# A change to a kernel

A Trainium2 kernel in raw Bass. Each change is traced through the code before it is run; then its result is given, and at the end why.

## The inputs

From the reference program:

~~~python
D_MODEL = 1024
BATCH = 1
SEQ = 256
DEPTH = 1
CHUNK = 64
MIX_WIDTH = D_MODEL
POOL_WIDTH = MIX_WIDTH // 2
POOL_WINDOWS = (2, 4, 8, 16)
POOL_GROUP = POOL_WIDTH // len(POOL_WINDOWS)
ATTN_HEADS = 8
HEAD_DIM = (MIX_WIDTH - POOL_WIDTH) // ATTN_HEADS
ATTN_WIDTH = ATTN_HEADS * HEAD_DIM
IDX_HEADS = 8
IDX_DIM = 64
TOPK_MAX = 256
Q_BLOCK = 128
ROPE_THETA = 10000.0
MEM_TOKENS = 256
MEM_HEADS = 4
MEM_HEAD_DIM = 128
MEM_WIDTH = MEM_HEADS * MEM_HEAD_DIM
N_GROUPS = 4
EXPERTS_PER_GROUP = 8
EXPERT_FF = 256
TOP_K_EXPERTS = 2
EPS = 1e-6
OFF_POOL = 0
OFF_Q = OFF_POOL + POOL_WIDTH
OFF_K = OFF_Q + ATTN_WIDTH
OFF_V = OFF_K + ATTN_WIDTH
OFF_QI = OFF_V + ATTN_WIDTH
OFF_KI = OFF_QI + IDX_HEADS * IDX_DIM
OFF_WI = OFF_KI + IDX_DIM
IN_COLS = OFF_WI + IDX_HEADS
GRID_W = 64
NA_HEADS = 8
NA_HEAD_DIM = 64
NA_WIN_ROWS_MAX = 8
NA_WIN_COLS = 16
NA_WIDTH = NA_HEADS * NA_HEAD_DIM
MLA_HEADS = 8
MLA_Q_RANK = 256
MLA_KV_RANK = 128
MLA_NOPE_DIM = 64
MLA_ROPE_DIM = 32
def setup_inputs(seed=0):
    out = dict(first_inputs(seed))
    for name, value in second_inputs(seed + 1).items():
        if name != "x":
            out[name + "_2"] = value
    return out
def setup_inputs(seed=0):
    import zlib
    import numpy as np
    out = dict(_drawn_inputs(seed))
    spreads = {}
    factors = {'q_norm': 8.0,
     'k_norm': 3.815,
     'xattn_norm': 6.514,
     'mem_norm': 8.0,
     'xattn_q_norm': 8.0,
     'xattn_k_norm': 4.551,
     'router_group_b': 40.747,
     'router_expert_b': 27.76,
     'g_norm1_2': 8.0,
     'g_na_q_2': 8.0,
     'g_na_k_2': 8.0,
     'na_rpb_2': 44.965,
     'g_q_lat_2': 8.0,
     'w_uq_2': 4.668,
     'g_kv_lat_2': 8.0,
     'g_mla_q_2': 8.0,
     'g_mla_k_2': 8.0,
     'ffn_norm': 7.555,
     'g_norm2_2': 8.0,
     'w_router_2': 4.473,
     'e_bias_2': 8.0,
     'w_exp_gate_2': 4.5,
     'w_exp_up_2': 4.215,
     'w_exp_down_2': 4.182,
     'w_sh_gate_2': 3.987,
     'w_sh_up_2': 3.697,
     'w_sh_down_2': 3.718}
    for name, (base, spread) in spreads.items():
        noise = np.random.default_rng([zlib.crc32(name.encode()), seed]).standard_normal(out[name].shape)
        drawn = base * np.exp(spread * noise) if base else spread * noise
        out[name] = __import__('jax').numpy.asarray(drawn.astype(out[name].dtype))
    for name, factor in factors.items():
        out[name] = (out[name] * factor).astype(out[name].dtype)
    return out
~~~

## The kernel

This version passes the check below. Parts that the changes do not touch are left out, as marked.

~~~python
from contextlib import ExitStack
import numpy as np
import concourse.bass as bass
from concourse import mybir
F32 = mybir.dt.float32
I32 = mybir.dt.int32
U32 = mybir.dt.uint32
ALU = mybir.AluOpType
ACT = mybir.ActivationFunctionType
X = mybir.AxisListType.X
P = 128
D = 1024
KD = D // P
S = 256
TT = S // P
EPS = 1e-6
HEADS = 8
# ... lines 18 to 21 left out
E2, G2, EPG2 = 64, 8, 8
# ... lines 23 to 35 left out
SLAB = 32
EXPERTS = {1: E1, 2: E2}
WHOLE = 64
QUADS = {1: (E1 + (S * TAKES[1] - E1) // SLAB + 3) // 4, 2: E2 // 4}
TILES = {1: QUADS[1] + 1, 2: WHOLE + QUADS[2] + 1}
# ... lines 41 to 95 left out
    A, V = "act", "dve"
# ... lines 97 to 170 left out
def build_program(nc, A, out, dbg=None):
    groups, jobs = plan_groups(), plan_jobs()
    group_at, reads_before = {}, {}
    for seg, listed in enumerate(groups):
# ... lines 175 to 177 left out
        for n, (key, reader) in enumerate(listed):
# ... lines 179 to 181 left out
    for seg, listed in enumerate(jobs):
# ... lines 183 to 187 left out
    with ctx:
        def sb(name, shape, dt=F32):
            return ctx.enter_context(nc.sbuf_tensor(name, shape, dt))[:]
        sems = {}
        def E(name):
            if name not in sems:
                sems[name] = ctx.enter_context(nc.semaphore(name))
            return sems[name]
# ... lines 196 to 199 left out
        Z = wring[:, 12288:12288 + 2 * Z2].rearrange("p (t n) -> p t n", t=2)
        qT = sb("qT", [P, 8, S])
        kT = sb("kT", [P, 8, S])
        qiT = sb("qiT", [P, 4, S])
        kiT = sb("kiT", [P, S])
        PR = sb("PR", [P, 2, HEADS, S])
        PT = sb("PT", [P, 16, P])
        yn = sb("yn", [P, 2, 512])
        yT = sb("yT", [P, 8, S])
        kmT_vm = sb("kmT_vm", [P, 8, S])
        bias = wring[:, 20288:20288 + 2 * HEADS * S].rearrange("p (t h s) -> p t h s", t=2, h=HEADS)
        quad_w = wring[:].rearrange("p (g j n) -> p g j n", g=3, j=4)
        gateB = sb("gateB", [P, 2, D])
        tmp = sb("tmp", [P, 2, D])
        ident = sb("ident", [P, P])
# ... lines 215 to 237 left out
        item_base = sb("item_base", [1, P + 1], I32)
        pairs_n = sb("pairs_n", [1, 2], I32)
        bank = ctx.enter_context(nc.psum_tensor("bank", [P, 8, 512], F32))[:]
# ... lines 241 to 245 left out
        tri, iota, tok_id, order = lists[:, 0:P], lists[:, P:2 * P], lists[:, 2 * P:2 * P + 2], lists[:, 2 * P + 2:]
# ... lines 247 to 251 left out
        PTf = PT[:].rearrange("p a b -> p (a b)")
# ... lines 253 to 256 left out
        shared = hT.rearrange("p a s -> p (a s)").rearrange("p (t d) -> p t d", t=2)
# ... lines 258 to 268 left out
        ysq = yTf[:, 1024:2048].rearrange("p (h n) -> p h n", h=2)
        silq, hidq = PTf[:, 1536:1792], PTf[:, 1792:2048]
# ... lines 271 to 278 stand in the diff
        mixT = PT[:].rearrange("p a b -> p (a b)")[:, 0:1024].rearrange("p (g s) -> p g s", g=4)
        poolw = PT[:].rearrange("p a b -> p (a b)")[:, 1024:1536].rearrange("p (g s) -> p g s", g=4)
        work = yn[:, :, 0:256]
        score = yn[:, :, 256:512]
        mb = PTf[:, 1536:2048].rearrange("p (t s) -> p t s", t=2)
# ... lines 284 to 286 left out
        kvm = kmT_vm[:].rearrange("p a s -> p (a s)").rearrange("p (t n) -> p t n", t=2)
# ... lines 288 to 296 left out
        def copied(engine, key):
            engine.wait_ge(E(f"bank_read_{group_at[key][3]}"), group_at[key][4])
# ... lines 299 to 335 left out
        def _(sp):
# ... lines 337 to 360 left out
            sp.dma_start(bass.AP(rpb_copies.tensor, 0, [[RPB + 1, 64], [1, RPB]]),
                         bass.AP(A["na_rpb_2"].tensor, 0, [[0, 64], [1, RPB]])).then_inc(E("rpb_copied"), 16)
            sp.dma_start(rw1[:, :, 0:4], A["router_group_w"][0].rearrange("(k p) n -> p k n", p=P)).then_inc(E("router_loaded"), 16)
            sp.dma_start(rw1[:, :, 4:36], A["router_expert_w"][0].rearrange("(k p) n -> p k n", p=P)).then_inc(E("router_loaded"), 16)
            def load_lane(n, g, j, e):
                sp.dma_start(quad_w[:, g, j, :], A[f"w{n}_pack"][bass.ds(e, 1), :, 2048 * g:2048 * (g + 1)].rearrange("o p n -> p (o n)"))\
                    .then_inc(E(f"moe{n}_quad_loaded{g}"), 16)
            def items():
                sp.wait_ge(E("moe2_experts_listed"), 1)
                pairs = pair_count(sp)
                def load_pair(i, again):
                    for s in range(2):
                        k = i * 2 + s
                        if again:
                            sp.wait_ge(E("moe2_gate_up_made"), k)
                            sp.wait_ge(E("moe2_experts_listed"), 1)
                        elif s == 1:
                            sp.wait_ge(E("moe2_first_rows_asked"), 1)
                            sp.wait_ge(E("moe2_experts_listed"), 1)
                        e = sp.value_load(item_expert[0:1, bass.ds(k, 1)], min_val=0, max_val=E2 - 1)
# ... lines 381 to 387 stand in the diff
                sp.wait_ge(E("bank_filled"), last_use("shdown"))
                sp.wait_ge(E("moe2_experts_listed"), 1)
# ... lines 390 to 395 stand in the diff
            def first_quad():
                sp.wait_ge(E("bank_filled"), last_use("wq"))
                for j in range(4):
                    load_lane(1, 0, j, j)
                sp.wait_ge(E("ada_steps_made"), ADA_GROUPS * ADA_STEPS - ADA_BUFFERS)
                sp.wait_ge(E("bank_filled"), group_at["mem.p.1.1"][2])
# ... lines 402 to 404 left out
                for j in range(4):
                    load_lane(1, 2, j, j)
                sp.wait_ge(E("xn_ready"), 6)
                sp.dma_start(xn_dram[1].rearrange("(t p) d -> p t d", p=P), tmp[:]).then_inc(E("xn_stored1"), 16)
# ... lines 409 to 429 stand in the diff
                with sp.Fori(3, quads_n) as i:
                    sp.wait_ge(E("moe1_experts_listed"), 1)
                    experts = [sp.value_load(item_expert[0:1, bass.ds(i * 4 + j, 1)], min_val=0, max_val=E1 - 1) for j in range(4)]
                    for g in range(3):
                        load_part(g, i, experts)
                return quads_n
# ... lines 436 to 456 stand in the diff
                    half = 64 * (r % 2)
                    for h in range(HEADS):
                        src = bass.AP(rpb_copies.tensor, h * 465 + (7 - r) * 31 + 15,
                                      [[RPB, 64], [31, 4], [1, 64]])
                        dst = bias[half:half + 64, r // 2, h, :].rearrange("p (a b) -> p a b", a=4)
                        sp.dma_start(dst, src).then_inc(E("bias_loaded"), 16)
            first_quad()
            quads_n = later_quads()
            for n, job in enumerate(jobs[1]):
                if n == 0:
                    sp.wait_ge(E("moe1_quad_gate_up_half"), quads_n)
                elif n == 2:
                    sp.wait_ge(E("moe1_quad_gate_up_made"), quads_n)
                load_job(job[0])
                if n == 2:
                    sp.wait_ge(E("moe1_quad_down_made"), quads_n)
                    neighbour_bias()
                if n >= len(jobs[1]) - 8:
                    a = n - (len(jobs[1]) - 8)
                    blocks = WHOLE // 8
                    sp.dma_start(y_dram[8 * a * P:(8 * a + blocks) * P].rearrange("(b p) d -> p b d", p=P),
                                 gateB[:, 1:2, :].broadcast_to([P, blocks, D])).then_inc(E("y_filled"), 16)
            sp.wait_ge(E("xn_ready"), 10)
            sp.dma_start(xn_dram[2].rearrange("(t p) d -> p t d", p=P), tmp[:]).then_inc(E("xn_stored2"), 16)
            assert loaded_value("shgu")[0] == 0 and loaded_value("shdown")[0] == 1 and loaded_value("route2")[0] == 2
            sp.wait_ge(E("bank_filled"), last_use("route2"))
# ... lines 483 to 491 stand in the diff
            nc.gpsimd.memset(ones[:], 1.0).then_inc(E("ones_ready"), 1)
            nc.gpsimd.memset(ident[:], 0.0).then_inc(E("ident_zero"), 1)
            pool.wait_ge(E("ident_zero"), 1)
            nc.gpsimd.affine_select(out=ident[:], in_=ident[:], compare_op=ALU.not_equal, fill=1.0, base=0,
# ... lines 496 to 503 left out
            for q in range(ADA_GROUPS * ADA_STEPS):
# ... lines 505 to 507 left out
                elif q == 2:
                    pool.wait_ge(E("bank_filled"), group_at["dsa.o.1"][2])
# ... lines 510 to 545 left out
            def quad_gathers(n, pairs):
# ... lines 547 to 553 left out
                def gather(q, taken, count):
                    pool.tensor_copy(token_now[:, 0:1], token_list[:, bass.ds(q + first, 1)]).then_inc(E(taken), 1)
                    pool.wait_ge(E(listed), 1)
                    pool.wait_ge(E(taken), count)
                    pool.indirect_dma_start(xq, None, xn_dram[n], bass.IndirectOffsetOnAxis(ap=token_now[:, 0:1], axis=0))\
                        .then_inc(E(f"moe{n}_quad_rows_fetched"), 16)
                if n == 2:
                    pool.wait_ge(E("moe2_rows_fetched0"), pairs * 16 + 16)
                    pool.sem_inc(E("moe2_items_ended"), 1)
                gather(0, f"moe{n}_quad_first_tokens", 1)
                if n == 1:
                    pool.wait_ge(E("moe1_quads_listed"), 1)
                    quads_n = quad_count(pool, n)
                else:
                    pool.wait_ge(E("moe2_result_stored0"), pairs * 16 + 16)
                    pool.wait_ge(E("moe2_result_stored1"), pairs * 16 + 16)
                    pool.sem_inc(E("moe2_items_ended"), 1)
# ... lines 571 to 574 left out
                with pool.Fori(2 * n - 1, quads_n + 1) as i:
# ... lines 576 to 578 left out
            pairs = gathers()
            quad_gathers(2, pairs)
        GAINS = 16 * (len(ROWS) + 3)
# ... lines 582 to 590 stand in the diff
                return bank[:, n % BANKS[seg], :]
            def closed(ins):
                made[0] += 1
                ins.then_inc(E("bank_filled"), 1)
            def linear(key, job, lhs, t, c0=0, n=None):
                b = opened(key)
# ... lines 597 to 601 left out
                for k in range(nk):
                    mm = nc.tensor.matmul(b[:, 0:n], lhs(k, t), w[:, k, c0:c0 + n], start=(k == 0), stop=(k == nk - 1))
# ... lines 604 to 606 left out
            def turn(key, pieces, rows_=P):
                b = opened(key)
                for j, piece in enumerate(pieces):
                    m = piece.shape[-1]
                    tr = nc.tensor.transpose(b[0:m, j * P:(j + 1) * P], piece, ident[:])
                closed(tr)
            def turn_half_x(name, src, ready, value, t):
                pe.wait_ge(E(ready), value)
                for half in range(2):
                    turn(f"{name}.{2 * t + half}", [src[:, t, (4 * half + j) * P:(4 * half + j + 1) * P] for j in range(4)])
            def turn_x(name, src, ready, before):
# ... lines 618 to 628 stand in the diff
                pieces = prob_pieces(heads, nk)
                pe.wait_ge(E("probs_made"), attend_value(name, t))
                for i in range(len(pieces) // 4):
                    turn(f"{name}.p.{t}.{i}", [PR[:, t, h, kt * P:(kt + 1) * P] for h, kt in pieces[4 * i:4 * i + 4]])
            def outputs(name, t, v, heads, dv, nk):
                pieces = prob_pieces(heads, nk)
                copied(pe, f"{name}.p.{t}.{len(pieces) // 4 - 1}")
                b = opened(f"{name}.o.{t}")
                for n, (h, kt) in enumerate(pieces):
                    mm = nc.tensor.matmul(b[:, h * dv:(h + 1) * dv], PT[:, n, :], v(h, kt),
# ... lines 639 to 643 left out
            def pair(src):
                return lambda h, t: src[64 * (h % 2):64 * (h % 2) + 64, h // 2, t * P:(t + 1) * P]
# ... lines 646 to 685 left out
            def gates_listed():
# ... lines 687 to 689 left out
                for q, (t, k) in enumerate(pieces):
                    mm = nc.tensor.matmul(b[:, 0:QUADS[2] + 1], onehot_slot[:, t, k, :], onehot_quad[:, t, k, :],
                                          start=(q == 0), stop=(q == len(pieces) - 1))
                closed(mm)
            def shares_listed():
                pe.wait_ge(E("moe1_routed"), route_value(1, "shares"))
                pieces = [(t, k) for t in range(2) for k in range(TAKES[1])]
                for q, (t, k) in enumerate(pieces):
                    mm = nc.tensor.matmul(bank[:, 7, 0:TILES[1]], quad_slot[:, t, k, :], quad_item[:, 1, t, k, :],
                                          start=(q == 0), stop=(q == len(pieces) - 1))
                mm.then_inc(E("moe1_shares_made"), 1)
            def quads(n, pairs):
                lane = [slice(SLAB * j, SLAB * (j + 1)) for j in range(4)]
                def turn_rows(fetched):
                    pe.wait_ge(E(f"moe{n}_quad_rows_fetched"), fetched)
                    for k in range(KD):
                        tr = nc.tensor.transpose(bank[:, 1 + k // 4, (k % 4) * P:(k % 4 + 1) * P], xq[:, k * P:(k + 1) * P], ident[:])
                    tr.then_inc(E(f"moe{n}_quad_rows_turned"), 1)
                def quad(i, first):
                    second = n == 1 and not first and isinstance(i, int)
                    pe.wait_ge(E(f"moe{n}_quad_rows_copied"), i)
                    for g in range(2):
                        if g == 0 and second:
# ... lines 713 to 723 stand in the diff
                    pe.wait_ge(E(f"moe{n}_quad_result_copied"), i)
                    turn_rows(i * 16 + 16)
# ... lines 726 to 750 stand in the diff
                turn_rows(16)
                quad(1, True)
# ... lines 753 to 755 left out
                quads_n = quad_count(pe, n)
                with pe.Fori(3 if n == 1 else 2, quads_n + 1) as i:
                    quad(i, False)
            def items():
                pe.wait_ge(E("moe2_listed"), 1)
                pairs = pair_count(pe)
                def turn_rows(slot, fetched):
                    pe.wait_ge(E(f"moe2_rows_fetched{slot}"), fetched)
                    for k in range(KD):
                        tr = nc.tensor.transpose(bank[:, 6 + k // 4, (k % 4) * P:(k % 4 + 1) * P], xg[:, slot, k * P:(k + 1) * P], ident[:])
                    tr.then_inc(E("moe2_rows_turned"), 1)
                turn_rows(0, 16)
                with pe.Fori(0, pairs) as i:
                    for s in range(2):
# ... lines 770 to 776 left out
                        mm.then_inc(E("moe2_gate_up_made"), 1)
# ... lines 778 to 795 left out
            def ada_steps(count):
                for q in range(ada_made[0], ada_made[0] + count):
# ... lines 798 to 804 left out
                    for j in range(4):
                        if k < KD:
                            mm = nc.tensor.matmul(bank[lane[j], 7, :], silc[:, k:k + 1].broadcast_to([P, SLAB]), w[:, 512 * j:512 * (j + 1)],
                                                  start=(k == 0), stop=False)
                        else:
                            mm = nc.tensor.matmul(bank[lane[j], 7, :], ones[0:1, 0:SLAB], w[0:1, 512 * j:512 * (j + 1)],
                                                  start=False, stop=True)
                    mm.then_inc(E("ada_steps_made"), 1)
                ada_made[0] += count
# ... lines 814 to 816 left out
            def gate_spread(i):
                g, j = ((1, 0), (1, 1), (2, 2), (2, 3))[i]
                b = opened(f"gate.{i}")
                closed(nc.tensor.matmul(b, ident[:, SLAB * j:SLAB * j + 1].broadcast_to([P, P]), mod_rows[g], start=True, stop=True))
            def z_columns(c, t):
# ... lines 822 to 833 stand in the diff
            def dsa_v(h, kt):
                return Z[:, kt, V0 + h * HD:V0 + (h + 1) * HD]
# ... lines 836 to 1037 left out
        def _(act):
# ... lines 1039 to 1070 left out
            def modulated(key, gain, shift, t):
                b = arrived(key)
                for k in range(4):
                    ins = nc.scalar.activation(hT[:, k, t * P:(t + 1) * P], b[:, k * P:(k + 1) * P], ACT.Identity,
                                               bias=shift[:, k:k + 1], scale=gain[:, k:k + 1])
                drained(ins)
# ... lines 1077 to 1080 left out
            def exponentials(name, t, heads, nk):
                act.wait_ge(E("scored"), attend_value(name, t))
                for h in range(heads):
                    ins = nc.scalar.activation(PR[:, t, h, 0:nk], PR[:, t, h, 0:nk], ACT.Exp, bias=st[:, 400 + 8 * t + h:401 + 8 * t + h],
                                               accum_out=st[:, 416 + 8 * t + h:417 + 8 * t + h])
                ins.then_inc(E("probs_made"), 1)
            def probs_turned(name, t, heads, nk):
                if t == 1:
                    act.wait_ge(E("bank_filled"), group_at[f"{name}.o.0"][2])
                for i in range(heads * (nk // P) // 4):
# ... lines 1091 to 1093 left out
            def items():
                act.wait_ge(E("moe2_listed"), 1)
# ... lines 1096 to 1102 stand in the diff
                    ins.then_inc(E("moe2_result_copied"), 1)
                    act.wait_ge(E("moe2_result_copied"), j + 2)
                    act.dma_start(y_dram[bass.ds(j * P, P)], ysb[:, slot, :]).then_inc(E(f"moe2_result_stored{slot}"), 16)
                with act.Fori(0, pairs) as i:
                    for s in range(2):
                        j = i * 2 + s
                        act.wait_ge(E("moe2_gate_up_made"), j + 2)
                        nc.scalar.activation(sil[:, s, :], bank[:, 2, 0:FF], ACT.Silu).then_inc(E("moe2_silu_made"), 1)
                        results(j, s, i * 16 + 16)
            def quads(n):
                act.wait_ge(E(f"moe{n}_quads_listed"), 1)
                quads_n = quad_count(act, n)
                with act.Fori(1, quads_n + 1) as i:
# ... lines 1116 to 1126 stand in the diff
            def z_columns(c, t):
                c0, w = Z_CHUNKS[c]
                copy(f"z.{c}.{t}", Z[:, t, c0:c0 + w])
            def index_scores(t):
                nk = (t + 1) * P
                for i, hs in enumerate(score_heads(HEADS, nk, True)):
                    copy(f"idx.{2 * t + i}", relu[t][:, hs[0]:hs[-1] + 1:2, 0:nk], lambda b: flat(b, len(hs), nk), ACT.Relu)
            def mod_row(g):
                act.wait_ge(E("ada_steps_made"), ADA_STEPS * (g + 1))
                nc.scalar.activation(mod_rows[g], bank[:, 7, :], ACT.Copy).then_inc(E("mod_rows_made"), 1)
# ... lines 1137 to 1277 left out
        def _(dve):
            V = nc.vector
            chain = [0]
            def link(ins):
                chain[0] += 1
                ins.then_inc(E("dve_step"), 1)
                dve.wait_ge(E("dve_step"), chain[0])
            def signal(name):
                dve.sem_inc(E(name), 1)
# ... lines 1287 to 1566 left out
            def quad_tokens(item, slot):
                i_n = TILES[1]
# ... lines 1569 to 1575 stand in the diff
            def quad_experts():
                e_n, i_n = E1, TILES[1]
                item_end = yn.rearrange("p t n -> p (t n)")[:, 6 * P:6 * P + e_n]
                link(V.tensor_scalar(item_end, start1[:, 1:e_n + 1], float(e_n), None, ALU.add))
                link(V.tensor_tensor(item_end, item_end, over(tok_id[:, 0:1], [P, e_n]), ALU.is_le))
                link(V.tensor_reduce(item_column[:, 0:1], item_end, X, ALU.add))
                link(V.tensor_scalar(item_column[:, 0:1], item_column[:, 0:1], float(e_n - 1), None, ALU.min))
                own = st[:, 374:375]
                link(V.tensor_scalar(own, tok_id[:, 0:1], float(e_n), None, ALU.is_lt))
                link(V.tensor_tensor(own, own, tok_id[:, 0:1], ALU.mult))
                link(V.tensor_tensor(item_column[:, 0:1], item_column[:, 0:1], own, ALU.add))
                routed(1, "item_column")
                b = arrived("tokens1")
                link(V.tensor_copy(token_list[:, 0:i_n], b[:, 0:i_n]))
                signal("moe1_tokens_listed")
                V.tensor_scalar(slot_lists[:, 2, 0:i_n], b[:, 0:i_n], float(P), None, ALU.subtract)
                drained(V.tensor_copy(slot_lists[:, 0, 0:i_n], b[:, 0:i_n]), "tokens1")
                settled()
                whole = st[0:1, 305:306]
                link(V.tensor_scalar(whole, start1[0:1, e_n:e_n + 1], 0.25, 0.375, ALU.mult, ALU.add))
                rounded(whole)
                link(V.tensor_scalar(whole, whole, float(FIXED_QUADS), None, ALU.add))
                link(V.tensor_copy(pairs_n[0:1, 1:2], whole))
                b = arrived("items1")
                drained(V.tensor_copy(item_expert[0:1, :], b[0:1, 0:P]), "items1")
                settled()
                signal("moe1_experts_listed")
            def quad_shares():
# ... lines 1604 to 1611 left out
                for t in range(2):
                    for k in range(2):
                        ins = V.tensor_scalar(quad_item[:, 1, t, k, :], iota[:, 0:i_n], item[:, t, k:k + 1], share[:, t, k:k + 1], ALU.is_equal, ALU.mult)
                link(ins)
# ... lines 1616 to 1622 stand in the diff
                def take_rows():
                    if shift is None:
                        for half in range(2):
                            ins = V.tensor_tensor(xqT[:, 4 * half:4 * half + 4, :], flat(bank[:, 1 + half, :], 4, P),
                                                  over(gain[:, 4 * half:4 * half + 4].unsqueeze(2), [P, 4, P]), ALU.mult)
                    else:
                        for k in range(KD):
                            ins = V.tensor_scalar(xqT[:, k, :], bank[:, 1 + k // 4, (k % 4) * P:(k % 4 + 1) * P],
                                                  gain[:, k:k + 1], shift[:, k:k + 1], ALU.mult, ALU.add)
                    ins.then_inc(E(f"moe{n}_quad_rows_copied"), 1)
# ... lines 1633 to 1639 stand in the diff
                    V.tensor_scalar(mix[:, P:S], iota, now[:, 2:3], now[:, 1:2], ALU.is_equal, ALU.mult).then_inc(E(f"moe{n}_mix_ready"), 1)
                def hidden(i):
                    dve.wait_ge(E(f"moe{n}_quad_silu_made"), i)
# ... lines 1643 to 1651 stand in the diff
                    dve.wait_ge(E("moe1_shares_made"), 1)
                    link(V.tensor_copy(slot_lists[:, 1, 0:TILES[1]], bank[:, 7, 0:TILES[1]]))
                    mixing(1)
                if n == 2:
                    for t in range(2):
                        step(t + 1)
# ... lines 1658 to 1667 stand in the diff
                signal("moe2_listed")
                pairs = pair_count(dve)
                tile_shares()
                quads_opened(2)
                def take_rows(slot):
                    for k in range(KD):
                        ins = V.tensor_scalar(xT[:, slot, k, :], bank[:, 6 + k // 4, (k % 4) * P:(k % 4 + 1) * P],
                                              gain[:, k:k + 1], shift[:, k:k + 1], ALU.mult, ALU.add)
                    ins.then_inc(E("moe2_rows_copied"), 1)
                dve.wait_ge(E("moe2_rows_turned"), 2)
                take_rows(0)
                with dve.Fori(0, pairs) as i:
                    for s in range(2):
                        j = i * 2 + s
                        dve.wait_ge(E("moe2_silu_made"), j + 1)
                        V.tensor_tensor(hidT[:, s, :, :].rearrange("p f w -> p (f w)"), bank[:, 2, FF:2 * FF], sil[:, s, :], ALU.mult).then_inc(E("moe2_hidden_made"), 1)
                        dve.wait_ge(E("moe2_rows_turned"), j + 3)
                        take_rows(1 - s)
            def add_results(t):
                for k in range(TAKES[2]):
                    q = t * TAKES[2] + k
                    dve.wait_ge(E(f"moe2_results_fetched{q % 4}"), 16 * (q // 4 + 1))
                    o = shared[:, t, :]
                    if k >= 1:
# ... lines 1692 to 1697 stand in the diff
            b = arrived("cols")
            drained(V.tensor_copy(cols[:, 0:N_COLS], b[:, 0:N_COLS]), "cols")
# ... lines 1700 to 1839 left out
            def gates_and_shares():
# ... lines 1841 to 1849 left out
                                         over(rk[:, t, :].unsqueeze(1), [P, 4, 8]), over(oh[:, t, :].unsqueeze(2), [P, 4, 8]), ALU.mult))
# ... lines 1851 to 1861 stand in the diff
                link(V.tensor_tensor(gs4[:, 8 * m:8 * m + 8], gs4[:, 8 * m:8 * m + 8], col(g), ALU.mult))
            norm_x("x4", x, tmp)
            for t in range(2):
                modulated("xT4", gs4[:, 0:8], modc[:, 0:8], t)
            dve.wait_ge(E("bias_loaded"), 16 * 4 * HEADS)
# ... lines 1867 to 1938 left out
            for t in range(2):
                key = f"route2.{t}"
                b = arrived(key)
                drained(V.tensor_copy(sc[:, t, :], b[:, 0:E2]), key)
# ... lines 1943 to 1968 left out
            for t in range(2):
                link(V.tensor_scalar(gates[:, t, 0:E2], sel[:, t, :], st[:, t:t + 1], 2.5, ALU.mult, ALU.mult))
# ... lines 1971 to 1991 stand in the diff
          'expert_w_gate', 'expert_w_up', 'expert_w_down', 'c_2', 'positions_2', 'w_ada_2', 'b_ada_2',
# ... lines 1993 to 2002 left out
    arrays, A = {}, {}
    data = {name: np.ascontiguousarray(inputs[name]) for name in INPUTS if not name.startswith(("expert_w_", "w_exp_")) and name not in PACKED}
    for n, (before, after) in {1: ("expert_w_", ""), 2: ("w_exp_", "_2")}.items():
# ... lines 2006 to 2020 left out
        A[name] = nc.dram_tensor(f"in_{name}", a.shape, mybir.dt.from_np(a.dtype), kind="ExternalInput").ap()
# ... lines 2022 to 2025 left out
~~~

## The check

Each version is built for the chip and then run in the instruction-level simulator with its race detector on. The run must end, and the outputs must be finite and agree with the reference within bounds. A version can fail by a data race, a semaphore race, a deadlock, NaN or inf, wrong values, a read of memory that it has not written, or a refusal by the build. The simulator fills memory that was never written with NaN and refuses most reads of bytes that still belong to an earlier tile. The race detector takes semaphore waits and drains, with what follows from them, as order. Queue order serves between TensorE's matmuls and transposes, except in the row-tile case below; on another engine it does not order a compute instruction's write after an earlier compute instruction's read, whatever the distance. It also counts as data races, when nothing orders them, two engines on one PSUM bank and 32-partition quadrant, reads included; two matmuls from different row tiles of one tiling mode into one bank and quadrant; and two Pool instructions in which different Q7 cores both read or both write the same 16 partitions, the cores being counted from each operand's start partition. A wait on an engine's compute instruction covers its earlier compute instructions. Most reads of SBUF or PSUM bytes last written under another tensor's name are refused, padding included.

## Change 1, to the kernel above

~~~diff
--- before.py
+++ after.py
@@ -271,8 +271,9 @@
         hidqT = kiT.rearrange("p (f w) -> p f w", f=2)
         quad_item = yTf[:, 1024:1024 + 2 * 2 * 2 * TILES[1]].rearrange("p (a t k q) -> p a t k q", t=2, k=2, a=2)
         quad_same = yTf[:, 1280:1280 + 4 * E1].rearrange("p (t k e) -> p t k e", t=2, k=2)
+        second_half = [kmT_vm[:].rearrange("p a s -> p (a s)"), tmp.rearrange("p t d -> p (t d)")]
         second_gate_up = [qT.rearrange("p a s -> p (a s)"), PRf[:, 0:2048], PRf[:, 2048:4096], hT.rearrange("p a s -> p (a s)")]
-        quad_slot = tmp.rearrange("p t d -> p (t d)")[:, 0:4 * P].rearrange("p (t k s) -> p t k s", t=2, k=2)
+        quad_slot = PTf[:, 0:4 * P].rearrange("p (t k s) -> p t k s", t=2, k=2)
         onehot_item = PRf[:, 0:16 * TILES[2]].rearrange("p (t k i) -> p t k i", t=2, k=8)
         onehot_quad = PRf[:, 2048:2048 + 16 * (QUADS[2] + 1)].rearrange("p (t k i) -> p t k i", t=2, k=8)
         onehot_slot = tmp.rearrange("p t d -> p (t d)").rearrange("p (t k s) -> p t k s", t=2, k=8)
@@ -381,7 +382,7 @@
                         sp.dma_start(item_gate_up(s).rearrange("p k n -> p (k n)"), A["w2_pack"][bass.ds(e, 1), :, 0:4096].rearrange("o p n -> p (o n)"))\
                             .then_inc(E(f"moe2_gate_up_loaded{s}"), 16)
                         if again:
-                            sp.wait_ge(E("moe2_down_made"), k - 1)
+                            sp.wait_ge(E("moe2_down_made"), k)
                         sp.dma_start(item_down(s).rearrange("p k n -> p (k n)"), A["w2_pack"][bass.ds(e, 1), :, 4096:6144].rearrange("o p n -> p (o n)"))\
                             .then_inc(E(f"moe2_down_loaded{s}"), 16)
                 load_pair(0, False)
@@ -390,6 +391,8 @@
                 for j in range(4):
                     e = sp.value_load(item_base[0:1, j:j + 1], min_val=0, max_val=E2 - 1)
                     load_lane(2, 0, j, e)
+                    if j >= 2:
+                        load_lane(2, 2, j, e)
                 with sp.Fori(1, pairs) as i:
                     load_pair(i, True)
                 return pairs
@@ -409,21 +412,26 @@
                 sp.wait_ge(E("bank_filled"), last_use("wo"))
                 for j in range(4):
                     load_lane(1, 1, j, j)
-                sp.wait_ge(E("bank_filled"), group_at["route1.1"][2])
+                sp.wait_ge(E("moe1_quad_rows_fetched"), 16)
                 load_second_gate_up(3)
+                for j in range(2):
+                    sp.dma_start(second_half[j], A["w1_pack"][4 + j, :, 2048:4096]).then_inc(E("moe1_second_half_loaded"), 16)
             def load_second_gate_up(j):
                 sp.dma_start(second_gate_up[j], A["w1_pack"][4 + j, :, 0:2048]).then_inc(E("moe1_second_gate_up_loaded"), 16)
             def later_quads():
                 freed = ("moe1_quad_gate_up_half", "moe1_quad_gate_up_made", "moe1_quad_down_made")
-                def load_part(g, made, experts):
+                def load_part(g, made, experts, lanes=range(4)):
                     sp.wait_ge(E(freed[g]), made)
-                    for j, e in enumerate(experts):
-                        load_lane(1, g, j, e)
+                    for j in lanes:
+                        load_lane(1, g, j, experts[j])
                 second, third = range(4, 8), range(8, 12)
                 load_part(0, 1, third)
-                load_part(1, 1, second)
+                sp.wait_ge(E(freed[1]), 1)
+                for j in (2, 3):
+                    sp.dma_start(quad_w[:, 1, j, :], A["w1_pack"][4 + j, :, 2048:4096]).then_inc(E("moe1_second_half_loaded"), 16)
+                load_part(1, 1, third, (0, 1))
                 load_part(2, 1, second)
-                load_part(1, 2, third)
+                load_part(1, 2, third, (2, 3))
                 load_part(2, 2, third)
                 sp.wait_ge(E("moe1_experts_listed"), 1)
                 quads_n = quad_count(sp, 1)
@@ -436,21 +444,25 @@
             def small_quads(pairs):
                 sp.wait_ge(E("moe2_experts_listed"), 1)
                 quads_n = quad_count(sp, 2)
-                def load_quad(i, again):
-                    experts = [sp.value_load(item_base[0:1, bass.ds(i * 4 + j, 1)], min_val=0, max_val=E2 - 1) for j in range(4)]
+                def quad_experts(i):
+                    return [sp.value_load(item_base[0:1, bass.ds(i * 4 + j, 1)], min_val=0, max_val=E2 - 1) for j in range(4)]
+                def lane_after(name, count, g, j, experts):
+                    sp.wait_ge(E(name), count)
+                    load_lane(2, g, j, experts[j])
+                experts = quad_experts(0)
+                lane_after("moe2_gate_up_made", pairs * 2, 1, 0, experts)
+                load_lane(2, 1, 1, experts[1])
+                lane_after("moe2_down_made", pairs * 2, 2, 0, experts)
+                lane_after("moe2_gate_up_made", pairs * 2 + 1, 1, 2, experts)
+                load_lane(2, 1, 3, experts[3])
+                lane_after("moe2_down_made", pairs * 2 + 1, 2, 1, experts)
+                with sp.Fori(1, quads_n) as i:
+                    sp.wait_ge(E("moe2_experts_listed"), 1)
+                    experts = quad_experts(i)
                     for g, freed in enumerate(("moe2_quad_gate_up_half", "moe2_quad_gate_up_made", "moe2_quad_down_made")):
-                        if again:
-                            sp.wait_ge(E(freed), i)
-                        elif g == 0:
-                            continue
-                        else:
-                            sp.wait_ge(E(("moe2_gate_up_made", "moe2_down_made")[g - 1]), pairs * 2 + (2 - g))
+                        sp.wait_ge(E(freed), i)
                         for j, e in enumerate(experts):
                             load_lane(2, g, j, e)
-                load_quad(0, False)
-                with sp.Fori(1, quads_n) as i:
-                    sp.wait_ge(E("moe2_experts_listed"), 1)
-                    load_quad(i, True)
             def neighbour_bias():
                 sp.wait_ge(E("rpb_copied"), 16)
                 for r in range(4):
@@ -483,9 +495,10 @@
             pairs = items()
             small_quads(pairs)
             for t in range(2):
-                sp.wait_ge(E("out_ready"), t + 1)
-                sp.dma_start(out[0][t * P:(t + 1) * P, :], x[:, t, :]).then_inc(E("out_stored"), 16)
-            sp.wait_ge(E("out_stored"), 32)
+                for half in range(2):
+                    sp.wait_ge(E("out_ready"), 2 * t + half + 1)
+                    sp.dma_start(out[0][t * P:(t + 1) * P, half * 512:(half + 1) * 512], x[:, t, half * 512:(half + 1) * 512]).then_inc(E("out_stored"), 16)
+            sp.wait_ge(E("out_stored"), 64)
         @block.gpsimd
         def _(pool):
             nc.gpsimd.memset(eps[:], EPS).then_inc(E("eps_ready"), 1)
@@ -582,9 +595,9 @@
         @block.tensor
         def _(pe):
             made = [0]
-            def opened(key):
+            def opened(key, ahead=0):
                 seg, n, value, reader, _ = group_at[key]
-                assert value == made[0] + 1, key
+                assert value == made[0] + 1 + ahead, key
                 if n >= BANKS[seg]:
                     _, _, _, before, count = group_at[groups[seg][n - BANKS[seg]][0]]
                     pe.wait_ge(E(f"bank_read_{before}"), count)
@@ -618,11 +631,23 @@
                 for t in range(2):
                     turn_half_x(name, src, ready, before + t + 1, t)
             def scores(name, t, q, k, heads, nk, paired):
-                for i, hs in enumerate(score_heads(heads, nk, paired)):
+                listed = score_heads(heads, nk, paired)
+                if paired:
+                    for i in range(0, len(listed), 2):
+                        halves_of_rows(f"{name}.s.{t}", i, listed, q, k, t, nk)
+                    return
+                for i, hs in enumerate(listed):
                     b = opened(f"{name}.s.{t}.{i}")
                     for j, h in enumerate(hs):
                         mm = nc.tensor.matmul(b[:, j * nk:(j + 1) * nk], q(h, t), k(h, nk), start=True, stop=True)
                     closed(mm)
+            def halves_of_rows(name, i, listed, q, k, t, nk):
+                even, odd = opened(f"{name}.{i}"), opened(f"{name}.{i + 1}", 1)
+                for j, (h0, h1) in enumerate(zip(listed[i], listed[i + 1])):
+                    first = nc.tensor.matmul(even[:, j * nk:(j + 1) * nk], q(h0, t), k(h0, nk), start=True, stop=True)
+                    second = nc.tensor.matmul(odd[:, j * nk:(j + 1) * nk], q(h1, t), k(h1, nk), start=True, stop=True)
+                closed(first)
+                closed(second)
             def prob_pieces(heads, nk):
                 return [(h, kt) for h in range(heads) for kt in range(nk // P)]
             def probs_turned(name, t, heads, nk):
@@ -713,11 +738,19 @@
                             pe.wait_ge(E("moe1_second_gate_up_loaded"), 64)
                         elif g == 0 and n == 1 and not first:
                             pe.wait_ge(E("moe1_quad_loaded0"), i * 64 - 64)
+                        elif g == 1 and second:
+                            pe.wait_ge(E("moe1_second_half_loaded"), 64)
+                        elif g == 1 and n == 1 and not first:
+                            pe.wait_ge(E("moe1_quad_loaded1"), i * 64 - 64)
                         else:
                             pe.wait_ge(E(f"moe{n}_quad_loaded{g}"), i * 64)
                         for k in range(4 * g, 4 * g + 4):
                             for j in range(4):
-                                w = second_gate_up[j] if g == 0 and second else quad_w[:, g, j, :]
+                                w = quad_w[:, g, j, :]
+                                if second and g == 0:
+                                    w = second_gate_up[j]
+                                elif second and j < 2:
+                                    w = second_half[j]
                                 mm = nc.tensor.matmul(bank[lane[j], 0, :], xqT[:, k, lane[j]], w[:, (k % 4) * 512:(k % 4 + 1) * 512],
                                                       start=(k == 0), stop=(k == KD - 1))
                         mm.then_inc(E((f"moe{n}_quad_gate_up_half", f"moe{n}_quad_gate_up_made")[g]), 1)
@@ -726,25 +759,26 @@
                     if n == 1 and first:
                         shares_listed()
                     pe.wait_ge(E(f"moe{n}_quad_hidden_made"), i)
-                    pe.wait_ge(E(f"moe{n}_quad_rows_copied"), i + 1)
                     for f in range(2):
-                        tr = nc.tensor.transpose(bank[:, 1, f * P:(f + 1) * P], hidq[:, f * P:(f + 1) * P], ident[:])
+                        tr = nc.tensor.transpose(bank[:, 3, f * P:(f + 1) * P], hidq[:, f * P:(f + 1) * P], ident[:])
                     tr.then_inc(E(f"moe{n}_quad_hidden_turned"), 1)
                     pe.wait_ge(E(f"moe{n}_quad_hidden_copied"), i)
                     pe.wait_ge(E(f"moe{n}_quad_loaded2"), i * 64)
-                    for half in range(2):
+                    for half in (1, 0):
+                        if half == 0:
+                            pe.wait_ge(E(f"moe{n}_quad_rows_copied"), i + 1)
                         for f in range(2):
                             for j in range(4):
                                 mm = nc.tensor.matmul(bank[lane[j], 2 + half, :], hidqT[:, f, lane[j]],
                                                       quad_w[:, 2, j, f * D + half * 512:f * D + (half + 1) * 512], start=(f == 0), stop=(f == 1))
-                    mm.then_inc(E(f"moe{n}_quad_down_made"), 1)
+                        mm.then_inc(E((f"moe{n}_quad_down_made", f"moe{n}_quad_down_half")[half]), 1)
                     pe.wait_ge(E(f"moe{n}_quad_result_copied"), i + 1)
                     pe.wait_ge(E(f"moe{n}_mix_ready"), i)
                     for t in range(2):
                         for half in range(2):
                             mm = nc.tensor.matmul(bank[:, 4 + 2 * t + half, :], mix[:, t * P:(t + 1) * P], ysq[:, half, :],
                                                   start=first, stop=False, skip_group_check=True)
-                    mm.then_inc(E(f"moe{n}_combined"), 1)
+                            mm.then_inc(E(f"moe{n}_combined"), 1)
                 if n == 2:
                     pe.wait_ge(E("moe2_rows_copied"), pairs * 2 + 1)
                     pe.wait_ge(E("moe2_result_copied"), pairs * 2 + 1)
@@ -822,12 +856,16 @@
                 linear(f"z.{c}.{t}", f"z.{c}", tok(hT), t)
             def index_scores(t):
                 nk = (t + 1) * P
-                for i, hs in enumerate(score_heads(HEADS, nk, True)):
-                    b = opened(f"idx.{2 * t + i}")
-                    for j, h in enumerate(hs):
-                        half = 64 * (h % 2)
-                        mm = nc.tensor.matmul(b[:, j * nk:(j + 1) * nk], pair(qiT)(h, t), kiT[half:half + 64, 0:nk], start=True, stop=True)
-                    closed(mm)
+                listed = score_heads(HEADS, nk, True)
+                def key_half(h, n):
+                    return kiT[64 * (h % 2):64 * (h % 2) + 64, 0:n]
+                for i in range(0, len(listed), 2):
+                    even, odd = opened(f"idx.{2 * t + i}"), opened(f"idx.{2 * t + i + 1}", 1)
+                    for j, (h0, h1) in enumerate(zip(listed[i], listed[i + 1])):
+                        first = nc.tensor.matmul(even[:, j * nk:(j + 1) * nk], pair(qiT)(h0, t), key_half(h0, nk), start=True, stop=True)
+                        second = nc.tensor.matmul(odd[:, j * nk:(j + 1) * nk], pair(qiT)(h1, t), key_half(h1, nk), start=True, stop=True)
+                    closed(first)
+                    closed(second)
             def both_columns(name, jobs_, lhs, t, c0):
                 for n in range(2):
                     linear(f"{name}.{n}.{t}", jobs_[n], lhs, t, c0=c0[n], n=512)
@@ -1096,7 +1134,7 @@
                 pairs = pair_count(act)
                 act.wait_ge(E("y_filled"), 16 * 8)
                 def results(j, slot, stored):
-                    act.wait_ge(E("moe2_down_made"), j + 1)
+                    act.wait_ge(E("moe2_down_made"), j + 2)
                     act.wait_ge(E(f"moe2_result_stored{slot}"), stored)
                     for half in range(2):
                         ins = nc.scalar.activation(ysb[:, slot, half * 512:(half + 1) * 512], bank[:, half, :], ACT.Copy)
@@ -1116,11 +1154,12 @@
                     act.wait_ge(E(f"moe{n}_quad_gate_up_made"), i)
                     nc.scalar.activation(silq, bank[:, 0, 0:FF], ACT.Silu).then_inc(E(f"moe{n}_quad_silu_made"), 1)
                     act.wait_ge(E(f"moe{n}_quad_hidden_turned"), i)
-                    nc.scalar.activation(hidqT, bank[:, 1, 0:2 * P].rearrange("p (f w) -> p f w", f=2), ACT.Copy).then_inc(E(f"moe{n}_quad_hidden_copied"), 1)
-                    act.wait_ge(E(f"moe{n}_quad_down_made"), i)
-                    for half in range(2):
-                        ins = nc.scalar.activation(ysq[:, half, :], bank[:, 2 + half, :], ACT.Copy)
-                    ins.then_inc(E(f"moe{n}_quad_result_copied"), 1)
+                    nc.scalar.activation(hidqT, bank[:, 3, 0:2 * P].rearrange("p (f w) -> p f w", f=2), ACT.Copy).then_inc(E(f"moe{n}_quad_hidden_copied"), 1)
+                    if n == 1:
+                        act.wait_ge(E("moe1_quad_down_half"), i)
+                        nc.scalar.activation(ysq[:, 1, :], bank[:, 3, :], ACT.Copy)
+                        act.wait_ge(E("moe1_quad_down_made"), i)
+                        nc.scalar.activation(ysq[:, 0, :], bank[:, 2, :], ACT.Copy).then_inc(E("moe1_quad_result_copied"), 1)
             norm_x("x1", tmp)
             copied(act, "cols")
             nc.scalar.activation(silc[:], cols[:, COL["c_2"]:COL["c_2"] + 8], ACT.Silu).then_inc(E("silc_ready"), 1)
@@ -1569,7 +1608,6 @@
                 for t in range(2):
                     for k in range(2):
                         V.tensor_scalar(quad_item[:, 0, t, k, :], iota[:, 0:i_n], item[:, t, k:k + 1], tok_id[:, t:t + 1], ALU.is_equal, ALU.mult)
-                dve.wait_ge(E("xn_stored1"), 16)
                 for t in range(2):
                     link(V.tensor_tensor(quad_slot[:, t], over(iota[:, 0:P].unsqueeze(1), [P, 2, P]), over(slot[:, t, 0:2].unsqueeze(2), [P, 2, P]), ALU.is_equal))
                 routed(1, "onehots")
@@ -1616,7 +1654,7 @@
                 routed(1, "shares")
             def quads_opened(n):
                 dve.sem_inc(E(f"moe{n}_quad_result_copied"), 1)
-                dve.sem_inc(E(f"moe{n}_combined"), 1)
+                dve.sem_inc(E(f"moe{n}_combined"), 4)
                 signal(f"moe{n}_quads_listed")
             def quads(n, gain, shift, listed=None):
                 quads_n = quad_count(dve, n)
@@ -1633,7 +1671,7 @@
                 dve.wait_ge(E(f"moe{n}_quad_rows_turned"), 1)
                 take_rows()
                 def mixing(i):
-                    dve.wait_ge(E(f"moe{n}_combined"), i)
+                    dve.wait_ge(E(f"moe{n}_combined"), i * 4)
                     V.tensor_copy(now, slot_lists[:, :, bass.ds(i - 1, 1)].rearrange("p a o -> p (a o)")).then_inc(E(f"moe{n}_now"), 1)
                     dve.wait_ge(E(f"moe{n}_now"), i)
                     V.tensor_scalar(mix[:, 0:P], iota, now[:, 0:1], now[:, 1:2], ALU.is_equal, ALU.mult)
@@ -1643,9 +1681,16 @@
                     V.tensor_tensor(hidq, bank[:, 0, FF:2 * FF], silq, ALU.mult).then_inc(E(f"moe{n}_quad_hidden_made"), 1)
                     dve.wait_ge(E(f"moe{n}_quad_rows_turned"), i + 1)
                     take_rows()
+                def gated_result(i):
+                    dve.wait_ge(E("moe2_quad_down_half"), i)
+                    V.tensor_tensor(ysq[:, 1, :], bank[:, 3, :], gateB[:, 1, 512:1024], ALU.mult)
+                    dve.wait_ge(E("moe2_quad_down_made"), i)
+                    V.tensor_tensor(ysq[:, 0, :], bank[:, 2, :], gateB[:, 1, 0:512], ALU.mult).then_inc(E("moe2_quad_result_copied"), 1)
                 def step(i):
                     mixing(i)
                     hidden(i)
+                    if n == 2:
+                        gated_result(i)
                 if n == 1:
                     listed()
                     hidden(1)
@@ -1658,10 +1703,19 @@
                         add_results(t)
                 with dve.Fori(n + 1, quads_n + 1) as i:
                     step(i)
-                dve.wait_ge(E(f"moe{n}_combined"), quads_n + 1)
+                for t in range(2):
+                    for half in range(2):
+                        dve.wait_ge(E(f"moe{n}_combined"), quads_n * 4 + (2 * t + half + 1))
+                        o = x[:, t, half * 512:(half + 1) * 512]
+                        link(V.tensor_tensor(o, bank[:, 4 + 2 * t + half, :], o, ALU.add))
+                        if n == 2:
+                            signal("out_ready")
+                    if n == 1:
+                        signal("x_added")
             def items(gain, shift):
                 dve.sem_inc(E("moe2_rows_turned"), 1)
                 dve.sem_inc(E("moe2_gate_up_made"), 1)
+                dve.sem_inc(E("moe2_down_made"), 1)
                 dve.sem_inc(E("moe2_result_copied"), 1)
                 dve.sem_inc(E("moe2_result_stored0"), 16)
                 dve.sem_inc(E("moe2_result_stored1"), 16)
@@ -1692,6 +1746,8 @@
                         dve.wait_ge(E("moe2_rows_added"), q)
                     V.scalar_tensor_tensor(o, yg[:, q % 4, :], share[:, t, k:k + 1], o, ALU.mult, ALU.add).then_inc(E("moe2_rows_added"), 1)
                 dve.wait_ge(E("moe2_rows_added"), (t + 1) * TAKES[2])
+                link(V.tensor_tensor(shared[:, t, :], shared[:, t, :], gateB[:, 1, :], ALU.mult))
+                link(V.tensor_tensor(x[:, t, :], x[:, t, :], shared[:, t, :], ALU.add))
             link(V.memset(gates[:], 0.0))
             dve.wait_ge(E("x_loaded"), 16)
             norm_x("x1", x, tmp)
@@ -1851,11 +1907,6 @@
                 quad_shares()
             quads_opened(1)
             quads(1, col("ffn_norm"), None, gates_and_shares)
-            for t in range(2):
-                for half in range(2):
-                    o = x[:, t, half * 512:(half + 1) * 512]
-                    link(V.tensor_tensor(o, bank[:, 4 + 2 * t + half, :], o, ALU.add))
-                signal("x_added")
             copied(dve, "modT.2")
             for m, g in ((0, "g_norm1_2"), (1, "g_norm2_2")):
                 link(V.tensor_scalar(gs4[:, 8 * m:8 * m + 8], modc[:, 16 * m + 8:16 * m + 16], 1.0, None, ALU.add))
@@ -1971,21 +2022,15 @@
             tile_starts()
             items(gs4[:, 8:16], modc[:, 16:24])
             quads(2, gs4[:, 8:16], modc[:, 16:24])
-            for t in range(2):
-                for half in range(2):
-                    o, g = shared[:, t, half * 512:(half + 1) * 512], gateB[:, 1, half * 512:(half + 1) * 512]
-                    link(V.tensor_tensor(o, bank[:, 4 + 2 * t + half, :], o, ALU.add))
-                    link(V.tensor_tensor(o, o, g, ALU.mult))
-                    link(V.tensor_tensor(x[:, t, half * 512:(half + 1) * 512], o, x[:, t, half * 512:(half + 1) * 512], ALU.add))
-                signal("out_ready")
 IDX_SCALE = (64 ** -0.5) * (8 ** -0.5)
 MAGIC = float(1.5 * 2 ** 23)
 PI_IN = 3.1415925
 TWO_PI_PARTS = (6.28125, 0.0019350051879882812, 3.019916050e-07)
 def score_heads(heads, nk, paired):
     per = 512 // nk
-    order = [h for parity in range(2) for h in range(parity, heads, 2)] if paired else list(range(heads))
-    return [order[i:i + per] for i in range(0, heads, per)]
+    if paired:
+        return [list(range(2 * i + parity, 2 * (i + per), 2)) for i in range(0, heads // 2, per) for parity in range(2)]
+    return [list(range(i, i + per)) for i in range(0, heads, per)]
 INPUTS = ['x', 'mem', 'mix_norm', 'w_in', 'pool_w', 'pool_scale', 'q_norm', 'k_norm', 'idx_k_norm', 'w_out',
           'xattn_norm', 'mem_norm', 'xattn_wq', 'xattn_wkv', 'xattn_q_norm', 'xattn_k_norm', 'xattn_wo',
           'ffn_norm', 'router_group_w', 'router_group_b', 'router_expert_w', 'router_expert_b',
~~~

### Trace

1. Hunks in order, without judgement.
- Views: `second_half` over `kmT_vm` and `tmp`; `quad_slot` moves from `tmp` to `PTf[:, 0:512]`.
- SP items: the `moe2_down_made` wait goes from k-1 to k; lanes (2,2) and (2,3) load early.
- SP first quads: the wait is now `moe1_quad_rows_fetched`; experts 4 and 5 load into `second_half`; `load_part` takes lanes.
- SP small quads: per-lane waits. Output goes in four stores, `out_stored` 64.
- PE: `opened(ahead)`, interleaved score pairs, new quad 2 weights, hidden transposes in bank 3, down half 1 before half 0, `combined` four per quad.
- ACT: the down wait is j+2; result copies only for n == 1, by half.
- DVE: an `xn_stored1` wait goes; `combined` scaled by 4; `gated_result`; x additions inside `quads`; gating in `add_results`.
- `score_heads`: paired order changes.

2. Does the item count shift stay consistent? `dve.sem_inc(E("moe2_down_made"), 1)` stands before `signal("moe2_listed")`, and PE's `items` waits for `moe2_listed`. So the value is 1 + items done. SP k=2 needs one item done (item 0, slot 0); k=3 needs item 1. ACT j=0 waits 2, one item; the last j waits 2·pairs+1, all items. All printed users agree.

3. Small quads. `moe2_gate_up_made` is also 1 + items. `pairs * 2` means 2·pairs-1 items, so the last slot-0 item is past; `pairs * 2 + 1` covers slot 1. The down waits read alike. The lines placing `item_gate_up` and `item_down` are left out. Sizes fit slots at lanes (1,0..1), (1,2..3), (2,0), (2,1), the grouping of the new loads. Counts: lanes (2,2), (2,3), (2,0), (2,1) give `moe2_quad_loaded2` 64 before PE's `i * 64` passes. Loop loads wait until PE has read the previous quad, so increments of two quads do not mix.

4. Early lanes (2,2), (2,3) are `wring` columns 20480 to 24575. `bias` spans 20288 to 24383, and neighbour attention reads it. The loads follow the wait on `last_use("shdown")`, and that matmul depends on the attention result. Whether an item buffer is aliased there is in lines left out.

5. Quad 2 weights. `second_half[0]` gets expert 4, `[1]` expert 5; lanes (1,2) and (1,3) get 6 and 7: 4·16 = 64, the value PE waits for. PE picks `second_half[j]` for g=1, j<2. Third-quad lanes (1,0..1) load after `moe1_quad_gate_up_made` 1, where quad 1 has ended its reads and quad 2 never reads them. Lanes (1,2..3) wait for 2. `moe1_quad_loaded1`: 64, 96, 128; quad 3 waits 3·64-64 = 128; loop trip 3 adds 64 for quad 4, which waits 192. Exact.

6. Are `tmp` and `kmT_vm` free at that load? The gather reads `xn_dram[1]`, stored from `tmp`, and its token list follows routing, hence the route matmuls and memory attention. A gather completion of 16 therefore follows their PE reads; the pool's explicit `xn_stored1` wait would be in lines left out. `hT` for `load_second_gate_up(3)` is covered by the same chain. Later, `norm_x("x4", x, tmp)` follows the final `combined` waits, after quad 2's reads.
Can SP hang here? Its xn store and `load_lane(1, 1, ...)` stand before the wait, and the printed gather waits for tokens only. No printed cycle.

7. `quad_slot` in PTf 0:512. Memory attention's PE reads of PT precede routing, so the DVE write is ordered. `silq` and `hidq` begin at 1536. `shares_listed` reads the whole slot table after DVE's writes, all under PT's name. The removed `xn_stored1` wait guarded a write into `tmp` that no longer exists. The homes of `xqT`, `xq` and `mix` are left out.

8. Bank 3 in quad i. Transposes wait for `hidden_made` i; bank 3's previous results were read before quad i-1's `result_copied` wait of i passed. ACT copies bank 3, and down half 1 waits for `hidden_copied` i. Bank 2 still holds turned rows for `take_rows`, so half 0 waits for `rows_copied` i+1. Does that deadlock for n=2? DVE runs `take_rows` inside `hidden(i)` before `gated_result(i)`; no. The tuple `[half]` gives `down_half` for 1 and `down_made` for 0; half 0 is last, so SP's use of `down_made` covers all of g=2. ACT or DVE reads bank 3 while PE writes bank 2: separate banks, which the Trainium skill says run clean.

9. Next turn: `turn_rows` into banks 1 and 2 waits for `result_copied` i, meaning quad i-1 was read. `ysq` is rewritten after `down_half` i, later on PE than combination i-1; TensorE matmuls complete in program order by the Trainium skill. In quad 1 `ysq` also overlaps `quad_item`, read by the earlier `shares_listed`.

10. `combined`: initial 4. Mixing 1 waits 4; mixing 2 waits 8, after quad 1's four. With Q quads the last raises 4Q to 4Q+4, in order t, half; the final waits 4Q+1 to 4Q+4 match banks 4 to 7. Each DVE read is of a bank PE has left. `x_added` is signalled after each t, `out_ready` after each half; SP waits 1 to 4, then 64.

11. Gating algebra. Before: x + g·(shared + combined). Now `add_results` adds g·shared, and `ysq` is multiplied by g before the row mix. g is per column and alike on all partitions (`gate_spread` broadcasts a column), so mixing tokens keeps it. Is gateB ready? The copier is left out; if ACT, `moe2_silu_made` waits cover its earlier work. Each gated product has one PSUM input. The new links stand outside `Fori`, so `chain` stays right.

12. Score pairs. nk=128: [0,2,4,6], [1,3,5,7]. nk=256: [0,2], [1,3], [4,6], [5,7]. Every list is adjacent even/odd, and ACT's `hs[0]:hs[-1]+1:2` fits. Keys idx.0 to 1 and 2 to 5 agree. `ahead=1` meets the assert. Can different row tiles meet in one bank? Even heads go to `even`, odd to `odd`, consecutive banks. `first` issues before `second`, so fills count in order; earlier occupants are held off by `bank_read`.

13. Every printed count and bank closes. The riskiest accesses are quad 2's weights in `tmp` and `kmT_vm`, closed by `sp.wait_ge(E("moe1_quad_rows_fetched"), 16)` and PE's wait of 64. Residual risk lies in aliases not printed. The forecast is a pass.

Verdict before the run: it passes the check (chance of passing: 77 in 100).

### Result

The version passed the check.

## Why change 1 passed

A near version failed with a semaphore race:

~~~text
SemaphoreRace: PE (I-1979) waits for semaphore $117 moe1_quad_loaded1 >= 96, which can be met by SP (I-124) (incremented it to 80), SP (I-125) (incremented it to 96) and also by SP (I-127) (incremented it to 112), SP (I-128) (incremented it to 128): on hardware the wait may pass after either.
~~~

From that version to this one:

~~~diff
--- before.py
+++ after.py
@@ -427,5 +427,7 @@
                 second, third = range(4, 8), range(8, 12)
                 load_part(0, 1, third)
-                load_part(1, 1, second, (2, 3))
+                sp.wait_ge(E(freed[1]), 1)
+                for j in (2, 3):
+                    sp.dma_start(quad_w[:, 1, j, :], A["w1_pack"][4 + j, :, 2048:4096]).then_inc(E("moe1_second_half_loaded"), 16)
                 load_part(1, 1, third, (0, 1))
                 load_part(2, 1, second)
@@ -737,8 +739,8 @@
                         elif g == 0 and n == 1 and not first:
                             pe.wait_ge(E("moe1_quad_loaded0"), i * 64 - 64)
+                        elif g == 1 and second:
+                            pe.wait_ge(E("moe1_second_half_loaded"), 64)
                         elif g == 1 and n == 1 and not first:
-                            pe.wait_ge(E("moe1_quad_loaded1"), i * 64 - 32)
-                            if second:
-                                pe.wait_ge(E("moe1_second_half_loaded"), 32)
+                            pe.wait_ge(E("moe1_quad_loaded1"), i * 64 - 64)
                         else:
                             pe.wait_ge(E(f"moe{n}_quad_loaded{g}"), i * 64)
~~~

The easiest place to break is quad 2's g=1 weights, because lanes (1,0) and (1,1) are refilled for quad 3 before quad 2 runs. Four loads (`second_half[0]`, `second_half[1]` and lanes 2 and 3) raise `moe1_second_half_loaded` by 16 each. PE waits for 64, the total the printed loads can reach, so only all four satisfy it.

`moe1_quad_loaded1` goes to 64 for quad 1. It reaches 96 by third lanes 0 and 1, which SP issues only after `moe1_quad_gate_up_made` 1. It reaches 128 by lanes 2 and 3 after 2. Quad 3 waits for `i * 64 - 64` = 128, and the next adds need `moe1_quad_gate_up_made` 3.

The near version put `load_part(1, 1, second, (2, 3))` and `load_part(1, 1, third, (0, 1))` on that one semaphore, both behind the same value 1. PE waited for 2·64-32 = 96. The message shows both ways there: 80 and 96 (likely second's lanes), or 112 and 128 (likely third's). The message shows the refusal: a wait is refused when it can also be met by increments that it did not count and that are ordered neither after the wait nor after the increments it counted. The Trainium skill's DMA page gives the chip side: with two DMAs in flight on one semaphore, the later one's engine completions can fill the count before the first has landed. The near version was not run on a chip.

The trace in hindsight. The forecast was right. Step 5 decided it: four loads of 16 make the 64 PE waits for on `moe1_second_half_loaded`, and `moe1_quad_loaded1` takes 64, 96, 128, then 192 for quad 4. It did not spell out that lanes 0 and 1 reach 96 with no wait placed at 96, which is what parts this version from the near one. Steps 3, 4, 6, 7 and 11 leaned on left-out lines: the item buffers' places, the pool's own store wait, the homes of `xqT`, `xq` and `mix`, and gateB's copier. The pass settles those doubts for the checker. It settles nothing about the chip.

To carry over. When DMA loads for two later steps are issued behind the same wait, and the later step's are ordered neither after the reader's wait nor after the earlier step's completions, check that they do not raise one semaphore on which a reader waits for a partial count; give the earlier step's loads a semaphore whose awaited value needs all of them.
